# A change to a kernel

A Trainium2 kernel in Tile. Each change is traced through the code before it is run; then its result is given, and at the end why.

## The inputs

From the reference program:

~~~python
D_MODEL = 1024
BATCH = 1
SEQ = 512
DEPTH = 1
DEC_BATCH = 1
DEC_SEQ = 1024
PAST_LEN = 128
CONV_WIDTH = D_MODEL
CONV_KERNEL = 31
CONV_PAD = CONV_KERNEL // 2
SGU_WIDTH = D_MODEL
SGU_GROUPS = 8
SGU_GROUP_DIM = SGU_WIDTH // SGU_GROUPS
CHUNK = 128
RMS_EPS = 1e-6
LN_EPS = 1e-5
IN_COLS_LIST = [CONV_WIDTH, CONV_WIDTH, CONV_WIDTH, SGU_WIDTH, SGU_WIDTH, SGU_WIDTH, D_MODEL, D_MODEL]
IN_COLS = int(sum(IN_COLS_LIST))
IN_SPLITS = [int(v) for v in np.cumsum(IN_COLS_LIST)[:-1]]
kernel_name = "hybrid_conv_sgu_gated_encoder"
_first_inputs = setup_inputs
_narrow_inputs = setup_inputs
~~~

The reference program's inputs, by name, type and shape:

~~~text
x_prompt: float32 [1, 512, 1024]
x_sample: float32 [1, 1024, 1024]
c_prompt: float32 [1, 1024]
c_sample: float32 [1, 1024]
w_ada: float32 [1, 1024, 3072]
b_ada: float32 [1, 3072]
g_pre: float32 [1, 1024]
w_in: float32 [1, 1024, 8192]
conv_w: float32 [1, 31, 1024]
conv_b: float32 [1, 1024]
conv_ln_g: float32 [1, 1024]
conv_ln_b: float32 [1, 1024]
conv_proj: float32 [1, 1024, 1024]
sgu_ln_g: float32 [1, 1024]
sgu_ln_b: float32 [1, 1024]
sgu_ws: float32 [1, 8, 128, 128]
sgu_bs: float32 [1, 8, 128]
sgu_proj: float32 [1, 1024, 1024]
w_out: float32 [1, 1024, 1024]
g_post: float32 [1, 1024]
~~~

## The kernel

This version passes the check below. Parts that the changes do not touch are left out, as marked.

~~~python
from contextlib import ExitStack
import concourse.bass as bass
import concourse.tile as tile
from concourse import mybir
from concourse._compat import with_exitstack
F32 = mybir.dt.float32
F32R = mybir.dt.float32r
I32 = mybir.dt.int32
AF = mybir.ActivationFunctionType
ALU = mybir.AluOpType
P = 128
D = 1024
NK = 8
T = 512
KW = 31
PAD = 15
EXT = 16
RMS_EPS = 1e-6
LN_EPS = 1e-5
PC = {}
_o = 0
for _n, _w in (("g_pre", 8), ("b_sh", 8), ("b_sc", 8), ("conv_b", 8), ("cln_g", 8), ("cln_b", 8),
               ("sln_g", 8), ("sln_b", 8), ("conv_w", 8 * KW), ("c", 16)):
    PC[_n] = _o
    _o += _w
NPAR = _o
DEBUG = False
class Step:
    def __init__(self, src, mm, a1=None, d1=None, a2=None, d2=None, pre=None):
        self.src, self.mm, self.a1, self.d1, self.a2, self.d2, self.pre = src, mm, a1, d1, a2, d2, pre
class Chain:
# ... lines 32 to 38 stand in the diff
    big = ctx.enter_context(tc.tile_pool(name="big", bufs=2))
    ring = ctx.enter_context(tc.tile_pool(name="ring", bufs=3))
    cvp = ctx.enter_context(tc.tile_pool(name="cvp", bufs=11))
# ... lines 42 to 61 stand in the diff
        clk["dve"] += cost
    def dwait(t):
        clk["dve"] = max(clk["dve"], t)
    def rsqrt_ops(y, v, t, c):
        ops = [
            lambda: V.tensor_scalar(y.bitcast(I32), v.bitcast(I32), 1, None, op0=ALU.logical_shift_right),
            lambda: V.tensor_scalar(y.bitcast(I32), y.bitcast(I32), -1, 0x5F3759DF, op0=ALU.mult, op1=ALU.add),
            lambda: V.tensor_scalar(v, v, -0.5, None, op0=ALU.mult),
        ]
        for _ in range(3):
            ops += [
                lambda: V.tensor_mul(t, y, y),
                lambda: V.tensor_mul(t, t, v),
                lambda: V.scalar_tensor_tensor(y, in0=t, scalar=1.5, in1=y, op0=ALU.add, op1=ALU.mult),
            ]
        return [(c, f) for f in ops]
    def rstd_small(ss, n, eps, rows=P, mean=True):
        r = smp.tile([P, 4], F32, tag="r", name="r")
        t = smp.tile([P, 4], F32, tag="t", name="t")
        a, b, v = r[:rows, :n], t[:rows, :n], ss[:rows, :n]
        dv(0.2, lambda: V.tensor_scalar(v, v, 1.0 / D if mean else 1.0, eps, op0=ALU.mult, op1=ALU.add))
        for c, f in rsqrt_ops(a, v, b, 0.2):
            dv(c, f)
        return r
    prm = cst.tile([P, NPAR], F32, name="prm")
    nc.sync.dma_start(prm, par)
    def pc(n, i):
        return prm[:, PC[n] + i:PC[n] + i + 1]
    def p8(n):
        return prm[:, PC[n]:PC[n] + 8]
    ones = cst.tile([P, P], F32, name="ones")
    onem = cst.tile([P, P], F32, name="onem")
    ident = cst.tile([P, P], F32, name="ident")
    V.memset(ones, 1.0)
    V.memset(onem, 1.0 / D)
    nc.gpsimd.affine_select(out=ident, in_=ones, pattern=[[1, P]], compare_op=ALU.is_equal, fill=0.0,
                            base=0, channel_multiplier=-1)
    a_t = cst.tile([P, 2, NK], F32, name="a_t")
    s_t = cst.tile([P, 2, NK], F32, name="s_t")
    sc = cst.tile([P, NK, 2], F32, name="sc")
    G = cst.tile([P, 2, D], F32, name="G")
# ... lines 103 to 105 left out
    steps = []
    raws, whs, wls = {}, {}, {}
    def load_w(s):
        if s < len(steps):
            t = ring.tile([P, D], F32, tag="raw", name="raw")
            nc.sync.dma_start(t, steps[s].src)
            raws[s] = t
    def split_hi(s):
        if s < len(steps):
            whs[s] = ring.tile([P, D], F32R, tag="hi", name="hi")
            S.copy(whs[s], raws[s])
    def split_lo(s):
        if s < len(steps):
            wls[s] = ring.tile([P, D], F32R, tag="lo", name="lo")
            w, h, r = wls[s], whs[s], raws.pop(s)
            dv(1.14, lambda: V.tensor_sub(w, r, h.bitcast(F32)))
    bg = []
    pe_items = []
    def fill(until, n=1000):
        while clk["dve"] < until and n > 0 and bg:
            try:
                r = next(bg[0])
            except StopIteration:
                bg.pop(0)
                continue
            if r == "wait":
                return
# ... lines 133 to 138 stand in the diff
        while nxt < NK or active:
            while len(active) < 2 and nxt < NK and nxt in t.hglu:
                active.append(Chain(nxt, t.hglu[nxt], cvp.tile([P, T + 32], F32, tag="cv", name="acc")))
                nxt += 1
            if not active:
                yield "wait"
                continue
            ch = active[0]
            if len(active) > 1 and ch is last:
                ch = active[1]
            acc = ch.acc[:, :T]
            win = ch.h[:, ch.k:ch.k + T]
            w = prm[:, PC["conv_w"] + ch.j * KW + ch.k:PC["conv_w"] + ch.j * KW + ch.k + 1]
            if ch.k == 0:
                b = pc("conv_b", ch.j)
                dv(0.36, lambda: V.tensor_scalar(acc, win, w, b, op0=ALU.mult, op1=ALU.add))
            else:
                dv(0.665 if ch is not last else 0.79,
                   lambda: V.scalar_tensor_tensor(acc, in0=win, scalar=w, in1=acc, op0=ALU.mult, op1=ALU.add))
            last = ch
            ch.k += 1
            if ch.k == KW:
                active.remove(ch)
                t.acc[ch.j] = ch.acc
# ... lines 163 to 177 stand in the diff
            yield "op"
            dv(0.6, lambda: V.tensor_add(w[1], leaf(2), leaf(3)))
            yield "op"
            for j in range(4, NK):
                dv(0.6, lambda: V.tensor_add(w[j % 2], w[j % 2], leaf(j)))
                yield "op"
            dv(0.7, lambda: V.tensor_add(w[0], w[0], w[1]))
# ... lines 185 to 222 stand in the diff
            yield "op"
    def mm_cols(dst, wh, wl, act, c0, n):
        wh3 = wh.rearrange("p (k c) -> p k c", k=NK)
        wl3 = wl.rearrange("p (k c) -> p k c", k=NK)
        for k in range(NK):
            hi, lo = act[:, 0, k, c0:c0 + n], act[:, 1, k, c0:c0 + n]
            PE.matmul(dst, lhsT=wh3[:, k, :], rhs=hi, start=(k == 0), stop=False)
            PE.matmul(dst, lhsT=wh3[:, k, :], rhs=lo, start=False, stop=False)
            PE.matmul(dst, lhsT=wl3[:, k, :], rhs=hi, start=False, stop=(k == NK - 1))
    def mm_rows(banks, wh, wl, act, kc):
        wh3 = wh.rearrange("p (k c) -> p k c", k=2)
        wl3 = wl.rearrange("p (k c) -> p k c", k=2)
        order = [(kk, i) for kk in range(2) for i in range(4)]
        if kc == 3:
            order = [(kk, i) for i in range(4) for kk in range(2)]
        for kk, i in order:
            k = 2 * kc + kk
            hi, lo = act[:, 0, k, i * P:(i + 1) * P], act[:, 1, k, i * P:(i + 1) * P]
            PE.matmul(banks[i], lhsT=hi, rhs=wh3[:, kk, :], start=(k == 0), stop=False)
# ... lines 242 to 307 stand in the diff
            S.copy(hi, src["f"])
        def d():
            dv(0.62, lambda: V.tensor_sub(lo, src["f"], hi.bitcast(F32)))
        return a, d
    def tile_steps(t, nxt):
        def col_step(src, act, a1=None, d1=None, d2=None, a2=None, pre=None, cols=((0, T),), box=None):
            def mm(wh, wl):
                for i, (c0, n) in enumerate(cols):
                    b = bank()
                    mm_cols(b[:, :n], wh, wl, act(), c0, n)
                    box[i] = b
            steps.append(Step(src, mm, a1, d1, a2, d2, pre))
        acols = {"p": ((0, T),), "sa": ((0, 264), (264, 264)), "sb": ((EXT, T - EXT),)}[t.kind]
        for j in range(NK):
            bv, bg_, st = {}, {}, {}
            def a1(st=st, bg_=bg_):
                for i, (c0, n) in enumerate(acols):
                    st[i] = wk()
                    S.activation(st[i][:, :n], bg_[i][:, :n], AF.Sigmoid)
            def d1(j=j, st=st, bv=bv):
                h = cvp.tile([P, T + 32], F32, tag="cv", name="hg")
                if t.kind == "sb":
# ... lines 330 to 332 left out
                if t.kind != "sa":
                    dv(0.08, lambda: V.memset(h[:, PAD + T:2 * PAD + T], 0.0))
                for i, (c0, n) in enumerate(acols):
                    dv(0.1 + n / 1000, lambda: V.tensor_mul(h[:, PAD + c0:PAD + c0 + n], bv[i][:, :n], st[i][:, :n]))
                if t.kind == "sa":
                    dv(0.1, lambda: V.tensor_copy(hsave[:, j, 0:31], h[:, T:T + 31]))
                t.hglu[j] = h
            col_step(w_blk[j], lambda: t.h, cols=acols, box=bv)
            col_step(w_blk[8 + j], lambda: t.h, cols=acols, box=bg_, a1=a1, d1=d1)
            if j == 0:
                st_first = steps[-2]
        for h in range(2):
            banks = []
            for kc in range(4):
                def mm(wh, wl, kc=kc, banks=banks):
                    if kc == 0:
                        banks[:] = [bank() for _ in range(4)]
# ... lines 350 to 357 stand in the diff
                    for i in range(4):
                        dv(0.65, lambda: V.bn_stats(out=t.bn[:, i, h * 6:h * 6 + 6], in_=t.v[:, i, h * T:(h + 1) * T]))
                def d2(h=h):
                    if h == 0:
                        return
                    mv = smp.tile([P, 4, 2], F32, tag="mv", name="mv")
                    for i in range(4):
                        dv(0.15, lambda: V.bn_aggr(out=mv[:, i, :], in_=t.bn[:, i, :].rearrange("p (c s) -> p c s", s=6)))
                    var = smp.tile([P, 4], F32, tag="ss", name="var")
                    dv(0.1, lambda: V.tensor_copy(var, mv[:, :, 1]))
                    r = rstd_small(var, 4, LN_EPS, mean=False)
                    for i in range(4):
                        dv(0.65, lambda: V.tensor_scalar(t.v[:, i, :], t.v[:, i, :], mv[:, i, 0:1], r[:, i:i + 1],
                                                         op0=ALU.subtract, op1=ALU.mult))
                last = kc == 3
                steps.append(Step(w_v[h, kc], mm, a1 if last else None, d1 if last else None, None,
                                  d2 if last else None))
        for g in range(NK):
            b = {}
# ... lines 377 to 383 stand in the diff
            b, st, src = {}, {}, {}
            def pre(g=g, st=st):
                m = bank()
                for i in range(4):
                    PE.matmul(m[:, i * P:(i + 1) * P], lhsT=t.v[:, i, g * P:(g + 1) * P], rhs=wsT_t[:, g, :],
                              start=True, stop=True)
                st["m"] = m
                return 1.1
            def a1(b=b, st=st):
                st["z"] = wk()
                S.activation(st["z"], b[0], AF.Silu)
            def d1(g=g, st=st, src=src):
                if g == 0:
                    t.hB = new_big()
                mx = wk()
                z = st["z"]
                dv(0.66, lambda: V.scalar_tensor_tensor(
# ... lines 401 to 407 stand in the diff
                split_act(t.hB, g, src)[0]()
            def d2(g=g, src=src):
                split_act(t.hB, g, src)[1]()
            col_step(w_blk[40 + g], lambda: t.h, a1=a1, d1=d1, a2=a2, d2=d2, pre=pre, box=b)
        sg = {}
        def gB(co):
            b = {}
            def a1():
                sg[co] = wk()
                S.activation(sg[co], b[0], AF.Sigmoid)
            col_step(w_blk[56 + co], lambda: t.h, a1=a1, box=b)
        def pB(co):
            b = {}
            def d1():
# ... lines 422 to 428 stand in the diff
            gB(co)
            pB(co - 1)
        pB(7)
        def gA(co):
            b = {}
# ... lines 434 to 440 stand in the diff
            def a1():
                if j == 0:
                    t.hA = new_big()
                while t.xn <= j:
                    assert next(bg[0]) == "op", "the convolution is late"
                st["z"] = wk()
                S.activation(st["z"], b[0], AF.Silu)
                ac = t.acc[j][:, :T]
                S.activation(ac, ac, AF.Silu, bias=pc("cln_b", j), scale=pc("cln_g", j))
            def d1():
                z = st["z"]
                ac = t.acc.pop(j)[:, :T]
                dv(0.62, lambda: V.tensor_mul(z, z, ac))
                src["f"] = z
            def a2():
                split_act(t.hA, j, src)[0]()
            def d2():
                split_act(t.hA, j, src)[1]()
            col_step(w_blk[16 + j], lambda: t.h, a1=a1, d1=d1, a2=a2, d2=d2, box=b)
        for co in range(NK):
            gA(co)
        for j in range(NK):
            Z(j)
        t.z_end = len(steps)
        for co in range(NK):
            b, src = {}, {}
# ... lines 467 to 475 stand in the diff
                split_act(t.m, co, src)[0]()
            def d2(co=co, src=src):
                split_act(t.m, co, src)[1]()
            col_step(cproj[co], lambda: t.hA, d1=d1, a2=a2, d2=d2, box=b)
        for h in range(2):
            banks = []
            for kc in range(4):
                def mm(wh, wl, kc=kc, banks=banks):
                    if kc == 0:
                        banks[:] = [bank() for _ in range(4)]
                    mm_rows(banks, wh, wl, t.m, kc)
# ... lines 487 to 595 stand in the diff
    nc.sync.dma_start(bsb, bs.to_broadcast([P, D]))
    def pe_later(lag, cost, fn):
        box = {}
        def go():
            box["b"] = fn()
            box["t"] = clk["pe"]
        pe_items.append((clk["dve"] + lag, cost, go))
        return box
    def bias_gen():
        for h in range(2):
            def go(h=h):
                b = bank()
                PE.matmul(b, lhsT=ones, rhs=wsT_t[:, 4 * h:4 * h + 4, :], start=True, stop=True)
                return b
            box = pe_later(25.0, 0.86, go)
            while "b" not in box or clk["dve"] < box["t"] + 0.3:
                yield "wait"
            for i in range(4):
                gi = 4 * h + i
                dv(0.25, lambda: V.scalar_tensor_tensor(
                    bias_t[:, gi, :], in0=box["b"][:, i * P:(i + 1) * P], scalar=pc("sln_b", gi),
                    in1=bsb[:, gi * P:(gi + 1) * P], op0=ALU.mult, op1=ALU.add))
                yield "op"
    pieces = {}
    live = [0]
    def gate_load(s):
        z0 = tl[0].z_end - NK
        if s == z0 + 1:
            for n, src in (("b", b_gate), ("g", g_post)):
                pieces[n] = obp.tile([P, D], F32, tag="ob", name="gb")
                nc.sync.dma_start(pieces[n], src.to_broadcast([P, D]))
        if z0 < s < z0 + 24:
            busy = len(tl[0].acc) + live[0]
            while busy < 10 and live[0] >= 0 and gate_load.i < 16:
                i = gate_load.i
                a = cvp.tile([P, T + 32], F32, tag="cv", name="agate")
                nc.sync.dma_start(a[:, :T], w_ada[4 + i // NK, :, i % NK, :])
                pieces[i] = (a, clk["dve"] + 6.0)
# ... lines 634 to 637 left out
    def gate_gen():
        for c in range(2):
            ts_ = [wk(), wk()]
            for k in range(NK):
                while c * NK + k not in pieces or clk["dve"] < pieces[c * NK + k][1]:
                    yield "wait"
                a = pieces.pop(c * NK + k)[0][:, :T]
                live[0] -= 1
                for g in range(2):
                    w = sc[:, k, g:g + 1]
                    if k == 0:
                        dv(0.36, lambda: V.tensor_scalar(ts_[g], a, w, None, op0=ALU.mult))
                    else:
                        dv(0.665, lambda: V.scalar_tensor_tensor(ts_[g], in0=a, scalar=w, in1=ts_[g],
                                                                 op0=ALU.mult, op1=ALU.add))
                yield "op"
            boxes = []
            for g in range(2):
                def go(g=g, ts_=ts_):
                    b = bank()
                    PE.matmul(b, lhsT=ones, rhs=ts_[g], start=True, stop=True)
                    return b
                boxes.append(pe_later(0.5, 0.86, go))
            for g in range(2):
                box = boxes[g]
                while "b" not in box or clk["dve"] < box["t"] + 0.3:
                    yield "wait"
                o = G[:, g, c * T:(c + 1) * T]
                dv(0.65, lambda: V.tensor_add(o, box["b"], pieces["b"][:, c * T:(c + 1) * T]))
                dv(0.65, lambda: V.tensor_mul(o, o, pieces["g"][:, c * T:(c + 1) * T]))
                yield "op"
    clk["pe"] = clk["dve"] = 0.0
    bg.append(bias_gen())
    n = len(steps)
    for s in range(n + 1):
        p = steps[s - 1] if s > 0 else None
        st = steps[s] if s < n else None
        if DEBUG and (s % 8 == 0  or (s+24)%88==0):
            tt = tl[[i for i in range(3) if firsts[i] <= s][-1]] if s < n else tl[-1]
            print(s, s - firsts[tl.index(tt)], "pe %.1f dve %.1f" % (clk["pe"], clk["dve"]), len(bg), len(tt.acc), tt.xn)
        if s in firsts:
            bg.append(conv_gen(tl[firsts.index(s)]))
        gate_load(s)
        if s == tl[0].z_end - NK + 1:
            bg.append(gate_gen())
        for it in list(pe_items):
            if it[0] <= clk["pe"]:
                pe_items.remove(it)
                it[2]()
                clk["pe"] += it[1]
        pe0 = clk["pe"]
        if st is not None:
            if st.pre:
                clk["pe"] += st.pre()
            clk["pe"] += 5.15
        pe1 = clk["pe"]
        if p is not None and p.a1:
            p.a1()
        split_hi(s + 2)
        fill(pe0 + 0.5)
        if p is not None and p.d1:
            dwait(pe0 + 0.7)
            p.d1()
        if p is not None and p.a2:
            p.a2()
        fill(pe1 - 1.5, 2)
        split_lo(s + 2)
        if p is not None and p.d2:
            p.d2()
        if st is not None:
            st.mm(whs.pop(s), wls.pop(s))
        load_w(s + 4)
# ... lines 710 to 717 stand in the diff
    def cols(v):
        return v.reshape(8, 128).T
    def blocks(w):
# ... lines 721 to 726 stand in the diff
    par = np.concatenate([cols(f["g_pre"][0]), cols(b_ada[0:1024]), cols(b_ada[1024:2048]), cols(f["conv_b"][0]),
                          cols(f["conv_ln_g"][0]), cols(f["conv_ln_b"][0]), cols(f["sgu_ln_g"][0]),
                          cols(f["sgu_ln_b"][0]), conv_w, c2], axis=1)
# ... lines 730 to 735 stand in the diff
        wsT=f["sgu_ws"][0].transpose(2, 0, 1),
        bs=f["sgu_bs"][0].reshape(1, 1024), b_gate=b_ada[2048:3072].reshape(1, 1024),
        g_post=f["g_post"][0].reshape(1, 1024),
    )
    return {k: np.ascontiguousarray(v) for k, v in out.items()}
def kernel(**inputs):
    import numpy as _np
    import concourse.bacc as _bacc
    import concourse.tile as _tile
    from concourse import mybir as _mybir
    from concourse.bass_utils import run_bass_kernel_spmd as _run
    lay = _layout(_np, inputs)
    nc = _bacc.Bacc("TRN2", target_bir_lowering=False, num_devices=1)
    arrays, args = {}, []
    for name in _INS:
        a = lay[name]
        arrays[f"in_{name}_dram"] = a
        args.append(nc.dram_tensor(f"in_{name}_dram", a.shape, _mybir.dt.from_np(a.dtype), kind="ExternalInput").ap())
    for i, (shape, dtype) in enumerate(_OUTS):
        dt = _mybir.dt.from_np(_np.dtype(dtype))
        args.append(nc.dram_tensor(f"out_{i}_dram", shape, dt, kind="ExternalOutput").ap())
    with _tile.TileContext(nc) as tc:
        layer_kernel(tc, *args)
    r = _run(nc, [arrays], core_ids=[0])
    got = tuple(r.results[0][f"out_{i}_dram"] for i in range(len(_OUTS)))
    return got[0].reshape(1, 512, 1024), got[1].reshape(1, 1024, 1024)
~~~

## The check

Each version is built for the chip and then run in the instruction-level simulator with its race detector on. The run must end, and the outputs must be finite and agree with the reference within bounds. A version can fail by a data race, a semaphore race, a deadlock, NaN or inf, wrong values, a read of memory that it has not written, or a refusal by the build. The simulator fills memory that was never written with NaN and refuses most reads of bytes that still belong to an earlier tile. Tile gives a tile its slot at its first write; tiles of one tag take their slots in the order in which the code first writes them, while other ready work may be reordered; a deadlock over slots is found when the kernel is built.

## Change 1, to the kernel above

~~~diff
--- before.py
+++ after.py
@@ -32,7 +32,7 @@
     def __init__(self, j, h, acc):
         self.j, self.h, self.acc, self.k = j, h, acc, 0
 @with_exitstack
-def layer_kernel(ctx: ExitStack, tc, x_p, x_s, par, w_blk, w_v, cproj, sproj, w_out, w_ada, wsT, bs,
+def layer_kernel(ctx: ExitStack, tc, x_p, x_s, xt_p, xt_a, xt_b, par, w_blk, w_v, cproj, sproj, w_out, w_ada, wsT, bs,
                  b_gate, g_post, y_p, y_s):
     nc = tc.nc
     cst = ctx.enter_context(tc.tile_pool(name="cst", bufs=1))
@@ -42,20 +42,22 @@
     xyp = ctx.enter_context(tc.tile_pool(name="xyp", bufs=1))
     wkp = ctx.enter_context(tc.tile_pool(name="wkp", bufs=10))
     obp = ctx.enter_context(tc.tile_pool(name="obp", bufs=2))
-    smp = ctx.enter_context(tc.tile_pool(name="smp", bufs=4))
+    smp = ctx.enter_context(tc.tile_pool(name="smp", bufs=3))
     ps = ctx.enter_context(tc.tile_pool(name="ps", bufs=8, space=bass.MemoryType.PSUM))
     ctx.enter_context(tc.manual_schedule())
     V, S, PE = nc.vector, nc.scalar, nc.tensor
     def bank():
         return ps.tile([P, T], F32, tag="b", name="b")
     def wk(n=T):
-        return wkp.tile([P, n], F32, tag="wk", name="wk")
+        return wkp.tile([P, T + EXT], F32, tag="wk", name="wk")[:, :n]
     def new_big():
         return big.tile([P, 2, NK, T + EXT], F32R, tag="big", name="big")
-    def xslot():
-        return xyp.tile([P, 4, D], F32, tag="X", name="X")
+    def xslot(w=T):
+        return xyp.tile([P, NK, w], F32, tag="X", name="X")
+    def tok(t):
+        return t.rearrange("p (i h) d -> p i (h d)", i=4)
     def yslot():
-        return xyp.tile([P, 4, D], F32, tag="Y", name="Y")
+        return xyp.tile([P, NK, T], F32, tag="Y", name="Y")
     clk = {"pe": 0.0, "dve": 0.0}
     def dv(cost, fn):
         fn()
@@ -133,6 +135,51 @@
             n -= 1
     class Tile:
         pass
+    def bcast_mean(src, w):
+        box = {}
+        def go():
+            box["b"] = []
+            for c0, n in ((0, T), (T, w - T)):
+                if n > 0:
+                    b = bank()[:, :n]
+                    PE.matmul(b, lhsT=onem, rhs=src[:, c0:c0 + n], start=True, stop=True)
+                    box["b"].append(b)
+            box["t"] = clk["pe"]
+        pe_items.append((clk["dve"] + 0.3, 0.86, go))
+        while "b" not in box or clk["dve"] < box["t"] + 0.3:
+            yield "wait"
+        return box["b"]
+    def sum_squares(src, w, pre=None):
+        q, sq = [], {}
+        def add(j):
+            dv(0.62, lambda: V.tensor_add(q[j % 2], q[j % 2], sq.pop(j)))
+        for j in range(NK):
+            if pre is not None:
+                pre(j)
+            sq[j] = wk(w)
+            S.activation(sq[j], src(j), AF.Square)
+            yield "op"
+            if j < 2:
+                q.append(sq.pop(j))
+            elif j > 2:
+                add(j - 1)
+                yield "op"
+        add(NK - 1)
+        yield "op"
+        dv(0.75, lambda: V.tensor_add(q[0], q[0], q[1]))
+        yield "op"
+        return q[0]
+    def rstd_bcast(q, w, eps):
+        b = yield from bcast_mean(q, w)
+        v, y, tt = wk(w), wk(w), wk(w)
+        for i, bi in enumerate(b):
+            dv(0.62 if i == 0 else 0.1,
+               lambda: V.tensor_scalar(v[:, i * T:i * T + bi.shape[1]], bi, eps, None, op0=ALU.add))
+        yield "op"
+        for c, f in rsqrt_ops(y, v, tt, 0.7):
+            dv(c, f)
+            yield "op"
+        return y
     def conv_gen(t):
         active = []
         nxt, last = 0, None
@@ -163,15 +210,6 @@
                 del t.hglu[ch.j]
             yield "op"
         acc = [t.acc[j][:, :T] for j in range(NK)]
-        def pe_bcast(src):
-            box = {}
-            def go():
-                b = bank()
-                PE.matmul(b, lhsT=onem, rhs=src, start=True, stop=True)
-                box["b"] = b
-                box["t"] = clk["pe"]
-            pe_items.append((clk["dve"] + 0.5, 0.86, go))
-            return box
         def tree(leaf):
             w = [wk(), wk()]
             dv(0.6, lambda: V.tensor_add(w[0], leaf(0), leaf(1)))
@@ -185,38 +223,11 @@
             yield "op"
             return w[0]
         s_ = yield from tree(lambda j: acc[j])
-        box = pe_bcast(s_)
-        while "b" not in box or clk["dve"] < box["t"] + 0.3:
-            yield "wait"
-        sq = {}
-        for j in range(NK):
-            dv(0.65, lambda: V.tensor_sub(acc[j], acc[j], box["b"]))
-            sq[j] = wk()
-            S.activation(sq[j], acc[j], AF.Square)
-            if j % 2 and j > 2:
-                if j == 3:
-                    q0, q1 = wk(), wk()
-            yield "op"
-            if j == 3:
-                q = [sq[0], sq[1]]
-                dv(0.6, lambda: V.tensor_add(q[0], sq[0], sq[2]))
-                yield "op"
-            if j >= 4:
-                dv(0.6, lambda: V.tensor_add(q[(j - 1) % 2], q[(j - 1) % 2], sq[j - 1]))
-                yield "op"
-        dv(0.7, lambda: V.tensor_add(q[1], q[1], sq[7]))
-        yield "op"
-        dv(0.7, lambda: V.tensor_add(q[0], q[0], q[1]))
-        box = pe_bcast(q[0])
-        yield "op"
-        while "b" not in box or clk["dve"] < box["t"] + 0.3:
-            yield "wait"
-        v, y, tt = wk(), wk(), wk()
-        dv(0.6, lambda: V.tensor_scalar(v, box["b"], LN_EPS, None, op0=ALU.add))
-        yield "op"
-        for c, f in rsqrt_ops(y, v, tt, 0.7):
-            dv(c, f)
-            yield "op"
+        mean = yield from bcast_mean(s_, T)
+        def center(j):
+            dv(0.65, lambda: V.tensor_sub(acc[j], acc[j], mean[0]))
+        q = yield from sum_squares(lambda j: acc[j], T, center)
+        y = yield from rstd_bcast(q, T, LN_EPS)
         for j in range(NK):
             dv(0.6, lambda: V.tensor_mul(acc[j], acc[j], y))
             t.xn = j + 1
@@ -242,66 +253,27 @@
             PE.matmul(banks[i], lhsT=hi, rhs=wl3[:, kk, :], start=False, stop=False)
             PE.matmul(banks[i], lhsT=lo, rhs=wh3[:, kk, :], start=False, stop=(k == NK - 1))
     def prep_load(t):
-        t.x = xslot()
-        nc.sync.dma_start(t.x, t.xin.rearrange("(i p) d -> p i d", p=P))
-        if t.ext is not None:
-            t.xe = [wk(), wk()]
-            for h in range(2):
-                nc.sync.dma_start(t.xe[h][:EXT, :], t.ext[:, h * T:(h + 1) * T])
-    def prep_stats(t):
-        t.ss = smp.tile([P, 4], F32, tag="ss", name="ss")
-        junk = [wk(), wk()]
-        if t.ext is not None:
-            t.se = smp.tile([P, 4], F32, tag="ss", name="se")
-            for h in range(2):
-                S.activation(junk[h][:EXT, :], t.xe[h][:EXT, :], AF.Square,
-                             accum_out=t.se[:EXT, h:h + 1])
-        t.s2 = smp.tile([P, 8], F32, tag="s2", name="s2")
-        for i in range(4):
-            for h in range(2):
-                S.activation(junk[h], t.x[:, i, h * T:(h + 1) * T], AF.Square,
-                             accum_out=t.s2[:, h * 4 + i:h * 4 + i + 1])
-    def prep_norm(t):
-        dv(0.15, lambda: V.tensor_add(t.ss, t.s2[:, 0:4], t.s2[:, 4:8]))
-        r = rstd_small(t.ss, 4, RMS_EPS)
-        for i in range(4):
-            dv(0.65, lambda: V.tensor_scalar(t.x[:, i, :], t.x[:, i, :], r[:, i:i + 1], None, op0=ALU.mult))
-        if t.ext is not None:
-            dv(0.1, lambda: V.tensor_add(t.se[:EXT, 2:3], t.se[:EXT, 0:1], t.se[:EXT, 1:2]))
-            re = rstd_small(t.se[:, 2:3], 1, RMS_EPS, rows=EXT)
-            for e in t.xe:
-                dv(0.4, lambda: V.tensor_scalar(e[:EXT, :], e[:EXT, :], re[:EXT, 0:1], None, op0=ALU.mult))
-    def prep_tr(t, ks):
-        for k in ks:
-            b = bank()
-            for i in range(4):
-                PE.transpose(b[:, i * P:(i + 1) * P], t.x[:, i, k * P:(k + 1) * P], ident)
-            t.tr[k] = b
-    def prep_tr_ext(t):
-        b = bank()
+        t.x = xslot(t.w)
+        nc.sync.dma_start(t.x, t.xt)
+    def prep_gen(t):
+        w = t.w
+        q = yield from sum_squares(lambda k: t.x[:, k, :], w)
+        y = yield from rstd_bcast(q, w, RMS_EPS)
+        t.h = new_big()
+        def lo(k):
+            dv(0.68, lambda: V.scalar_tensor_tensor(
+                t.h[:, 1, k, :w], in0=t.x[:, k, :], scalar=s_t[:, t.g, k:k + 1], in1=t.h[:, 0, k, :w].bitcast(F32),
+                op0=ALU.add, op1=ALU.subtract))
         for k in range(NK):
-            PE.transpose(b[:, k * EXT:(k + 1) * EXT], t.xe[k // 4][:EXT, (k % 4) * P:(k % 4 + 1) * P], ident[:EXT, :EXT])
-        t.tre = b
-    def prep_mod(t, ks):
-        for k in ks:
-            b = t.tr.pop(k)
-            a, s = a_t[:, t.g, k:k + 1], s_t[:, t.g, k:k + 1]
-            hi = t.h[:, 0, k, 0:T]
-            S.activation(hi, b, AF.Identity, bias=s, scale=a)
-            f = wk()
-            dv(0.65, lambda: V.tensor_scalar(f, b, a, s, op0=ALU.mult, op1=ALU.add))
-            dv(0.65, lambda: V.tensor_sub(t.h[:, 1, k, 0:T], f, hi.bitcast(F32)))
-    def prep_mod_ext(t):
-        b3 = t.tre[:, :NK * EXT].rearrange("p (k e) -> p k e", k=NK)
-        f = wk()
-        f3 = f[:, :NK * EXT].rearrange("p (k e) -> p k e", k=NK)
-        hi, lo = t.h[:, 0, :, T:T + EXT], t.h[:, 1, :, T:T + EXT]
-        dv(0.3, lambda: V.tensor_tensor(out=f3, in0=b3, in1=a_t[:, t.g, :].unsqueeze(2).to_broadcast([P, NK, EXT]),
-                                        op=ALU.mult))
-        dv(0.3, lambda: V.tensor_tensor(out=f3, in0=f3, in1=s_t[:, t.g, :].unsqueeze(2).to_broadcast([P, NK, EXT]),
-                                        op=ALU.add))
-        S.copy(hi, f3)
-        dv(0.3, lambda: V.tensor_sub(lo, f3, hi.bitcast(F32)))
+            dv(0.68, lambda: V.scalar_tensor_tensor(t.x[:, k, :], in0=t.x[:, k, :], scalar=a_t[:, t.g, k:k + 1],
+                                                    in1=y, op0=ALU.mult, op1=ALU.mult))
+            S.activation(t.h[:, 0, k, :w], t.x[:, k, :], AF.Identity, bias=s_t[:, t.g, k:k + 1])
+            yield "op"
+            if k > 0:
+                lo(k - 1)
+                yield "op"
+        lo(NK - 1)
+        yield "op"
     def split_act(dst, k, src):
         hi, lo = dst[:, 0, k, 0:T], dst[:, 1, k, 0:T]
         def a():
@@ -350,8 +322,8 @@
                     mm_rows(banks, wh, wl, t.h, kc)
                 def a1(h=h, banks=banks):
                     if h == 0:
-                        t.v = xslot()
-                        t.bn = smp.tile([P, 4, 12], F32, tag="bn", name="bn")
+                        t.v = tok(xslot())
+                        t.bn = smp.tile([P, 4, 12], F32, tag="bn", name="bn", bufs=1)
                     for i in range(4):
                         S.activation(t.v[:, i, h * T:(h + 1) * T], banks[i], AF.Gelu_apprx_tanh)
                 def d1(h=h):
@@ -377,7 +349,7 @@
             def a1(g=g, b=b):
                 if g == 0:
                     t.u = yslot()
-                S.activation(uv(t.u, g), b[0], AF.Gelu_apprx_tanh)
+                S.activation(t.u[:, g, :], b[0], AF.Gelu_apprx_tanh)
             col_step(w_blk[24 + g], lambda: t.h, a1=a1, box=b)
         t.hB = None
         for g in range(NK):
@@ -401,7 +373,7 @@
                     mx.rearrange("p (i q) -> p i q", i=4), in0=st["m"].rearrange("p (i q) -> p i q", i=4),
                     scalar=pc("sln_g", g), in1=bias_t[:, g:g + 1, :].to_broadcast([P, 4, P]),
                     op0=ALU.mult, op1=ALU.add))
-                dv(0.6, lambda: V.tensor_mul(z, z, uv(t.u, g)))
+                dv(0.6, lambda: V.tensor_mul(z, z, t.u[:, g, :]))
                 dv(0.7, lambda: V.tensor_mul(mx, mx, z))
                 src["f"] = mx
             def a2(g=g, src=src):
@@ -422,7 +394,7 @@
                 if co == 0:
                     t.mB = xslot()
                 s_ = sg.pop(co)
-                dv(0.62, lambda: V.tensor_mul(uv(t.mB, co), b[0], s_))
+                dv(0.62, lambda: V.tensor_mul(t.mB[:, co, :], b[0], s_))
             col_step(sproj[co], lambda: t.hB, d1=d1, box=b)
         gB(0)
         for co in range(1, NK):
@@ -434,7 +406,7 @@
             def a1():
                 if co == 0:
                     t.sA = yslot()
-                S.activation(uv(t.sA, co), b[0], AF.Sigmoid)
+                S.activation(t.sA[:, co, :], b[0], AF.Sigmoid)
             col_step(w_blk[48 + co], lambda: t.h, a1=a1, box=b)
         def Z(j):
             b, st, src = {}, {}, {}
@@ -467,9 +439,9 @@
             def d1(co=co, b=b, src=src):
                 if co == 0:
                     t.m = new_big()
-                m = uv(t.mB, co)
+                m = t.mB[:, co, :]
                 f = wk()
-                dv(0.66, lambda: V.tensor_mul(f, b[0], uv(t.sA, co)))
+                dv(0.66, lambda: V.tensor_mul(f, b[0], t.sA[:, co, :]))
                 dv(0.7, lambda: V.tensor_add(f, f, m))
                 src["f"] = f
             def a2(co=co, src=src):
@@ -487,109 +459,168 @@
                 def a1(h=h, kc=kc, banks=banks):
                     if kc == 3:
                         if h == 0:
-                            t.o = yslot()
-                            t.q = [smp.tile([P, 4], F32, tag="q", name="q") for _ in range(2)]
+                            t.o = tok(yslot())
+                            t.q = smp.tile([P, 2, 4], F32, tag="q", name="q")
                         junk = wk()
                         for i in range(4):
-                            S.activation(junk, banks[i], AF.Square, accum_out=t.q[h][:, i:i + 1])
+                            S.activation(junk, banks[i], AF.Square, accum_out=t.q[:, h, i:i + 1])
                             if h == 0:
                                 S.copy(t.o[:, i, 0:T], banks[i])
                 def d1(h=h, kc=kc, banks=banks):
+                    if kc == 3 and h == 0:
+                        bg.insert(0, out_gain(t))
                     if kc == 3 and h == 1:
+                        if nxt is None:
+                            out_last(t, banks)
+                            return
                         for i in range(4):
-                            out_block(t, i, banks[i])
+                            dv(0.66, lambda: V.tensor_mul(t.o[:, i, T:D], banks[i], G[:, t.g, T:D]))
+                        bg.insert(0, out_gen(t))
                 steps.append(Step(w_out[h, kc], mm, a1, d1))
+        o0 = len(steps) - 8
         if nxt is not None:
-            o0 = len(steps) - 8
-            def hook(i, fn):
-                steps[o0 + i].extra = fn
-            hook(1, lambda: prep_load(nxt))
-            hook(4, lambda: (prep_stats(nxt), prep_norm(nxt)))
-            def h5():
-                nxt.h = new_big()
-                prep_tr(nxt, range(0, 2))
-                prep_mod(nxt, range(0, 2))
-            hook(5, h5)
-            hook(6, lambda: (prep_tr(nxt, range(2, 5)), prep_mod(nxt, range(2, 5))))
-            def h7():
-                prep_tr(nxt, range(5, 8))
-                prep_mod(nxt, range(5, 8))
-                if nxt.ext is not None:
-                    prep_tr_ext(nxt)
-                    prep_mod_ext(nxt)
-            hook(7, h7)
-    def uv(t, i):
-        return t[:, i // 2, (i % 2) * T:(i % 2) * T + T]
-    def out_block(t, i, b1):
+            def start():
+                prep_load(nxt)
+                nxt.t0 = clk["pe"] + 4.0
+            steps[o0].extra = start
+            steps[o0 + 1].extra = lambda: bg.append(prep_gen(nxt))
+            steps[o0 + 7].flush = True
+        else:
+            steps[o0].extra = lambda: out_load(t)
+    def out_load(t):
+        t.xr = tok(xslot())
+        for i in range(4):
+            nc.sync.dma_start(t.xr[:, i, :], t.xin[i * P:(i + 1) * P, :])
+    def out_gain(t):
+        for i in range(4):
+            dv(0.6, lambda: V.tensor_mul(t.o[:, i, 0:T], t.o[:, i, 0:T], G[:, t.g, 0:T]))
+            yield "op"
+    def out_rstd(t, i0, n):
         ss = smp.tile([P, 4], F32, tag="ss", name="ss")
-        dv(0.1, lambda: V.tensor_add(ss[:, 0:1], t.q[0][:, i:i + 1], t.q[1][:, i:i + 1]))
-        r = rstd_small(ss, 1, RMS_EPS)
-        ob = obp.tile([P, D], F32, tag="ob", name="ob")
-        nc.sync.dma_start(ob, t.xin[i * P:(i + 1) * P, :])
-        o0 = t.o[:, i, 0:T]
-        f = wk()
-        dv(0.66, lambda: V.scalar_tensor_tensor(o0, in0=o0, scalar=r[:, 0:1], in1=G[:, t.g, 0:T],
-                                                op0=ALU.mult, op1=ALU.mult))
-        dv(0.66, lambda: V.scalar_tensor_tensor(f, in0=b1, scalar=r[:, 0:1], in1=G[:, t.g, T:D],
-                                                op0=ALU.mult, op1=ALU.mult))
-        dv(0.6, lambda: V.tensor_add(ob[:, 0:T], ob[:, 0:T], o0))
-        dv(0.6, lambda: V.tensor_add(ob[:, T:D], ob[:, T:D], f))
-        nc.sync.dma_start(t.yout[i * P:(i + 1) * P, :], ob)
+        dv(0.1, lambda: V.tensor_add(ss[:, :n], t.q[:, 0, i0:i0 + n], t.q[:, 1, i0:i0 + n]))
+        return rstd_small(ss, n, RMS_EPS)
+    def out_add(t, i, r):
+        dv(1.2, lambda: V.scalar_tensor_tensor(t.xr[:, i, :], in0=t.o[:, i, :], scalar=r, in1=t.xr[:, i, :],
+                                               op0=ALU.mult, op1=ALU.add))
+        nc.sync.dma_start(t.yout[i * P:(i + 1) * P, :], t.xr[:, i, :])
+    def out_gen(t):
+        out_load(t)
+        t0 = clk["pe"] + 5.0
+        r = out_rstd(t, 0, 4)
+        yield "op"
+        while clk["dve"] < t0:
+            yield "wait"
+        for i in range(4):
+            out_add(t, i, r[:, i:i + 1])
+            yield "op"
+    def out_last(t, banks):
+        for i0 in (0, 2):
+            for i in (i0, i0 + 1):
+                V.tensor_mul(t.o[:, i, T:D], banks[i], G[:, t.g, T:D])
+            r = out_rstd(t, i0, 2)
+            for i in (i0, i0 + 1):
+                out_add(t, i, r[:, i - i0:i - i0 + 1])
     tl = []
-    for kind, g, xin, ext, yout in (("p", 0, x_p, None, y_p), ("sa", 1, x_s[0:T], x_s[T:T + EXT], y_s[0:T]),
-                                    ("sb", 1, x_s[T:2 * T], None, y_s[T:2 * T])):
+    for kind, g, xin, xt, yout in (("p", 0, x_p, xt_p, y_p), ("sa", 1, x_s[0:T], xt_a, y_s[0:T]),
+                                   ("sb", 1, x_s[T:2 * T], xt_b, y_s[T:2 * T])):
         t = Tile()
-        t.kind, t.g, t.xin, t.ext, t.yout = kind, g, xin, ext, yout
-        t.hglu, t.acc, t.tr, t.xn = {}, {}, {}, 0
+        t.kind, t.g, t.xin, t.xt, t.yout, t.w = kind, g, xin, xt, yout, xt.shape[2]
+        t.hglu, t.acc, t.xn = {}, {}, 0
         tl.append(t)
     firsts = []
     for i, t in enumerate(tl):
         firsts.append(len(steps))
         tile_steps(t, tl[i + 1] if i + 1 < 3 else None)
-    prep_load(tl[0])
-    ada = [None] * 6
+    t0 = tl[0]
+    t0.x = xslot()
+    for h in range(2):
+        nc.sync.dma_start(t0.x[:, 4 * h:4 * h + 4, :], t0.xt[:, 4 * h:4 * h + 4, :])
     abig = big.tile([P, 2, NK, T], F32, tag="big", name="abig")
-    for c in (0, 2):
-        ada[c] = [abig[:, c // 2, k, :] for k in range(NK)]
-        nc.sync.dma_start(abig[:, c // 2], w_ada[c])
     ay = yslot()
-    ada[1] = [uv(ay, k) for k in range(NK)]
-    nc.sync.dma_start(ay.rearrange("p a d -> p (a d)"), w_ada[1].rearrange("p k c -> p (k c)"))
-    ada[3] = []
+    ada = {0: abig[:, 0], 2: abig[:, 1], 1: ay}
+    for c in (0, 2, 1):
+        for h in range(2):
+            nc.sync.dma_start(ada[c][:, 4 * h:4 * h + 4, :], w_ada[c, :, 4 * h:4 * h + 4, :])
+    acv = []
     for k in range(NK):
         a = cvp.tile([P, T + 32], F32, tag="cv", name="ada3")
         nc.sync.dma_start(a[:, :T], w_ada[3, :, k, :])
-        ada[3].append(a[:, :T])
+        acv.append(a[:, :T])
     for s in range(3):
         load_w(s)
-    S.activation(sc, prm[:, PC["c"]:PC["c"] + 16].rearrange("p (k g) -> p k g", g=2), AF.Silu)
-    prep_stats(tl[0])
-    prep_norm(tl[0])
-    tl[0].h = new_big()
-    modr = [wk() for _ in range(4)]
-    prep_tr(tl[0], range(0, 3))
-    for c in (0, 2, 1, 3):
+    cs = prm[:, PC["c"]:PC["c"] + 16].rearrange("p (k g) -> p k g", g=2)
+    sc4 = smp.tile([P, NK, 4], F32, tag="sc4", name="sc4", bufs=1)
+    sc4r = smp.tile([P, NK, 4], F32R, tag="sc4r", name="sc4r", bufs=1)
+    V.memset(sc4, 0.0)
+    S.activation(sc, cs, AF.Silu)
+    S.copy(sc4[:, :, 0:2], sc)
+    S.copy(sc4r[:, :, 0:2], sc)
+    V.tensor_sub(sc4r[:, :, 2:4], sc, sc4r[:, :, 0:2].bitcast(F32))
+    sq = []
+    b_ss = bank()
+    for k in range(NK):
+        q = wk()
+        S.activation(q, t0.x[:, k, :], AF.Square)
+        PE.matmul(b_ss, lhsT=onem, rhs=q, start=(k == 0), stop=(k == NK - 1))
+    modr = [None] * 4
+    t0.h = new_big()
+    def mod_rows(c):
         b = bank()
-        for k in range(NK):
-            PE.matmul(b[0:2, :], lhsT=sc[:, k, :], rhs=ada[c][k], start=(k == 0), stop=(k == NK - 1))
-        S.copy(modr[c][0:2, :], b[0:2, :])
+        if c in (0, 2):
+            for k in range(NK):
+                PE.matmul(b[0:4, :], lhsT=sc4[:, k, :], rhs=ada[c][:, k, :], start=(k == 0), stop=(k == NK - 1))
+        else:
+            for k0 in range(0, NK, 2):
+                hi = ring.tile([P, 2, T], F32R, tag="hi", name="ahi")
+                lo = ring.tile([P, 2, T], F32R, tag="lo", name="alo")
+                if c == 1:
+                    S.copy(hi, ada[c][:, k0:k0 + 2, :])
+                    V.tensor_sub(lo, ada[c][:, k0:k0 + 2, :], hi.bitcast(F32))
+                else:
+                    for i in range(2):
+                        S.copy(hi[:, i, :], acv[k0 + i])
+                        V.tensor_sub(lo[:, i, :], acv[k0 + i], hi[:, i, :].bitcast(F32))
+                for i in range(2):
+                    k = k0 + i
+                    PE.matmul(b[0:4, :], lhsT=sc4r[:, k, :], rhs=hi[:, i, :], start=(k == 0), stop=False)
+                    PE.matmul(b[0:4, :], lhsT=sc4r[:, k, :], rhs=lo[:, i, :], start=False, stop=(k == NK - 1))
+        modr[c] = wk()
+        S.copy(modr[c][0:4, :], b[0:4, :])
+    mod_rows(0)
+    mod_rows(2)
+    v0, y0, tt0 = wk(), wk(), wk()
+    V.tensor_scalar(v0, b_ss, RMS_EPS, None, op0=ALU.add)
+    for c, f in rsqrt_ops(y0, v0, tt0, 0.7):
+        f()
+    for k in range(NK):
+        V.tensor_mul(t0.x[:, k, :], t0.x[:, k, :], y0)
+    mod_rows(1)
+    mod_rows(3)
     mt = bank()
     for j in range(16):
-        PE.transpose(mt[:, 2 * j:2 * j + 2], modr[j // 4][0:2, (j % 4) * P:(j % 4 + 1) * P], ident[0:2, 0:2])
-    bsc1 = smp.tile([P, 8], F32, tag="s2", name="bsc1")
+        PE.transpose(mt[:, 4 * j:4 * j + 4], modr[j // 4][0:4, (j % 4) * P:(j % 4 + 1) * P], ident[0:4, 0:4])
+    mts = smp.tile([P, 2, NK, 4], F32, tag="mts", name="mts", bufs=1)
+    mtg = smp.tile([P, 2, 2, NK], F32, tag="mtg", name="mtg", bufs=1)
+    S.copy(mts.rearrange("p m k f -> p (m k f)"), mt[:, 0:64])
+    bsc1 = smp.tile([P, 8], F32, tag="s2", name="bsc1", bufs=1)
     V.tensor_scalar(bsc1, p8("b_sc"), 1.0, None, op0=ALU.add)
-    mt3 = mt[:, 0:32].rearrange("p (m k g) -> p m k g", m=2, g=2)
     for g in range(2):
-        V.tensor_tensor(out=s_t[:, g, :], in0=mt3[:, 0, :, g], in1=p8("b_sh"), op=ALU.add)
-        V.tensor_tensor(out=a_t[:, g, :], in0=mt3[:, 1, :, g], in1=bsc1, op=ALU.add)
+        V.tensor_tensor(out=mtg[:, g], in0=mts[:, :, :, g], in1=mts[:, :, :, 2 + g], op=ALU.add)
+        V.tensor_tensor(out=s_t[:, g, :], in0=mtg[:, g, 0, :], in1=p8("b_sh"), op=ALU.add)
+        V.tensor_tensor(out=a_t[:, g, :], in0=mtg[:, g, 1, :], in1=bsc1, op=ALU.add)
         V.tensor_mul(a_t[:, g, :], a_t[:, g, :], p8("g_pre"))
     split_hi(0)
     split_lo(0)
-    split_hi(1)
-    split_lo(1)
-    prep_mod(tl[0], range(0, 3))
-    prep_tr(tl[0], range(3, 8))
-    prep_mod(tl[0], range(3, 8))
+    for k in range(NK):
+        a, s_ = a_t[:, 0, k:k + 1], s_t[:, 0, k:k + 1]
+        hi = t0.h[:, 0, k, 0:T]
+        S.activation(hi, t0.x[:, k, :], AF.Identity, bias=s_, scale=a)
+        f = wk()
+        V.tensor_scalar(f, t0.x[:, k, :], a, s_, op0=ALU.mult, op1=ALU.add)
+        V.tensor_sub(t0.h[:, 1, k, 0:T], f, hi.bitcast(F32))
+        if k == 3:
+            split_hi(1)
+            split_lo(1)
     load_w(3)
     bsb = obp.tile([P, D], F32, tag="ob", name="bsb")
     nc.sync.dma_start(wsT_t, wsT)
@@ -710,8 +741,11 @@
         if st is not None and getattr(st, "extra", None):
             st.extra()
         fill(pe1 + 0.4)
+        if st is not None and getattr(st, "flush", False):
+            for r in bg.pop():
+                assert r == "op", "the next tile's input is late"
         dwait(pe0 + 0.5)
-_INS = ["x_p", "x_s", "par", "w_blk", "w_v", "cproj", "sproj", "w_out", "w_ada", "wsT", "bs", "b_gate", "g_post"]
+_INS = ["x_p", "x_s", "xt_p", "xt_a", "xt_b", "par", "w_blk", "w_v", "cproj", "sproj", "w_out", "w_ada", "wsT", "bs", "b_gate", "g_post"]
 _OUTS = [((512, 1024), "float32"), ((1024, 1024), "float32")]
 def _layout(np, i):
     f = {k: np.asarray(v) for k, v in i.items()}
@@ -721,6 +755,8 @@
         return w.reshape(8, 128, -1, 128).transpose(2, 1, 0, 3).reshape(-1, 128, 1024)
     def halves(w):
         return w.reshape(4, 2, 128, 2, 512).transpose(3, 0, 2, 1, 4).reshape(2, 4, 128, 1024)
+    def chan(x):
+        return x.T.reshape(8, 128, -1).transpose(1, 0, 2)
     b_ada = f["b_ada"][0]
     conv_w = f["conv_w"][0].reshape(31, 8, 128).transpose(2, 1, 0).reshape(128, 248)
     c2 = np.stack([f["c_prompt"][0], f["c_sample"][0]]).reshape(2, 8, 128).transpose(2, 1, 0).reshape(128, 16)
@@ -730,6 +766,7 @@
     w_in = f["w_in"][0]
     out = dict(
         x_p=f["x_prompt"][0], x_s=f["x_sample"][0], par=par,
+        xt_p=chan(f["x_prompt"][0]), xt_a=chan(f["x_sample"][0][:528]), xt_b=chan(f["x_sample"][0][512:]),
         w_blk=blocks(w_in), w_v=halves(w_in[:, 4096:5120]),
         cproj=blocks(f["conv_proj"][0]), sproj=blocks(f["sgu_proj"][0]), w_out=halves(f["w_out"][0]),
         w_ada=f["w_ada"][0].reshape(8, 128, 6, 512).transpose(2, 1, 0, 3),
~~~

### Trace

1. Hunks in order.
- Signature: adds `xt_p, xt_a, xt_b`.
- Pools: `smp` goes from 4 to 3 buffers. `wk` slots widen to 528. `X` becomes `[P, NK, w]`, `Y` becomes `[P, NK, T]`, and `tok` views them as `[P, 4, 1024]`.
- New generators `bcast_mean`, `sum_squares` and `rstd_bcast` use tags `wk` and `b`. `conv_gen` now uses them.
- The row-layout prep and its PE transposes go. `prep_gen` normalises a channel-major x and writes `t.h`.
- `uv` indexing becomes `[:, co, :]`. `bn` gets `bufs=1`. `q` becomes `[P,2,4]`.
- The output path becomes `out_gain`, `out_gen`, `out_last`, with `xr` in tag `X`.
- The prologue gets `sc4`, `sc4r`, `mod_rows`, `mts`, `mtg`. The main loop gets `flush`. The layout gets `chan`.

2. Space, in bytes per partition.
- `cst`: prm 328·4 = 1312, three 512 tiles = 1536, a_t, s_t and sc 192, G 8192. `wsT_t`, `bias_t` and `hsave` are declared in left-out lines; their uses imply 4096 + 4096 + 992. Sum 20416.
- `big` 2·33792 = 67584; `ring` 9·4096 = 36864; `cvp` 11·2176 = 23936; X 16896; Y 16384; `wkp` 10·2112 = 21120; `obp` 8192.
- `smp` with 32-byte rounding: ss, r, t, mv, q at 3·32 each = 480, bn 192, s2 32, sc4 128, sc4r 128, mts 256, mtg 128 = 1344.
- Total 212736. The Trainium skill gives about 208 KiB usable on trn2, which is 212992. The margin is 256 bytes, resting on the implied sizes.

3. Layout. `chan` gives channel k·128+p at `[p, k, token]`, the same split as `blocks` and `cols`. `xt_a` takes tokens 0–527 (w = 528) and `xt_b` takes 512–1023. For "sa", the columns `(0, 264), (264, 264)` end at 528, and `prep_gen` writes `:w` of both halves. No unwritten tail is read.

4. `sum_squares` by trips: j = 0 and 1 fill `q`; j = 2 only stores `sq[2]`; j = 3 adds 2; j = 7 adds 6; then `add(NK - 1)` adds 7 and `q[0]` takes `q[1]`. All eight squares count once. `onem` holds 1/D, so the result is the mean, and `eps` follows. For w = 528 the loop yields banks of 512 and 16 columns, copied to `v[:, 0:512]` and `v[:, 512:528]`. Each DVE instruction has one PSUM input.

5. `prep_gen` values: x becomes x·a·y, hi is its rounding after adding s, and lo is `(x + s) - hi`. `lo(k-1)` follows hi k-1 in code, and `lo(NK - 1)` closes the last. The arithmetic matches the old modulation.

6. Prologue shift and scale rows.
- For c = 0 and 2, `V.memset(sc4, 0.0)` covers columns 2:4, so rows 2 and 3 are finite zeros.
- For c = 1 and 3, `sc4r` columns 0:2 are hi and 2:4 are lo, both written before use. hi and lo of the weights accumulate in one group, `start=(k == 0)` to the last lo matmul.
- Transposes write `mt[:, 4j:4j+4]`, j = 0..15, filling the 64 columns that `S.copy` reads. Index 4j+f is (m, k, f), with j // 8 = m. `mts[..., g] + mts[..., 2 + g]` sums hi and lo parts from SBUF, so two PSUM operands never meet.
- Does restarting each transpose spoil earlier columns? `first_mm` clears bits, not data, as the Trainium skill says of PSUM, and nothing accumulates there.

7. Slots of `X` and `Y`.
- X: x, v, mB, nxt.x, xr, next v. At step o0, cproj 7's `p.d1` (last read of mB) comes before `st.extra()`, so `prep_load` follows it. `flush` at o0+7 emits every remaining read of nxt.x. The next v comes about 20 steps later, after four `out_add`s at the front of `bg`.
- Y: sA's last read is in cproj 7's d1, and `t.o` starts at o0+4. Its last read is in `out_gen`, before the next `t.u`.

8. `big` has two slots. At nxt.h the live tile is `t.m`; hA's last matmul was issued at step o0-1. In the prologue abig and t0.h are two. `ring` hi/lo: eight half-pairs pass through three slots, each consumed by its matmuls before the next pair needs one.

9. `wk` and banks. In the prologue, v0, y0, tt0 and four modr make seven, below ten. In the loop, sums hold about four, gate sums two, step temporaries two. Banks: w_out h=0 holds 4 plus 2 for the broadcast, so 6 of 8. The h=0 banks are last read in a1 at o0+4, before that step's mm takes four more.

10. Can `flush` meet "wait" or an empty `bg`?
- Take step o0+1 as time 0. DVE reaches about 1.84 after `split_lo`; six adds bring it to 5.56, past 5.55. The last 0.75 add runs at o0+2, so the matmul item is queued there and issued at o0+3. No "wait" remains by o0+7.
- The work left at o0+3 is about 0.72 + 8.4 + 10.9, plus 2.4 for `out_gain`. Steps o0+3 to o0+7 absorb about 4.2 + 3.5 + 12. Some 2.7 remains at the flush, so `prep_gen` is still last in `bg` and `bg.pop()` takes it.
- For tile 0, `gate_gen` stands ahead. Its 25 or so units must fit in the spare of Z and cproj, about 35; a spill of a few units still leaves steps for the broadcast.

11. Is G written before `out_gain` reads `G[:, t.g, 0:T]` at o0+4? The c = 0 half needs about 13 units after `gate_gen` starts, near z0+1. Sixteen steps separate them, so that half is emitted first. Column half T:D is read only at o0+8 or by the last tile.

12. Output. `t.o[:, i, 0:T]` is multiplied by G in `out_gain`, queued ahead of `out_gen`, and all four finish in the fills after o0+4. For the last tile, `out_load` runs at o0 and `out_last` in the final d1. `t.q[:, 0, ...]` and `t.q[:, 1, ...]` are both written by accumulators before `out_rstd`. The result r·(o·G) + x equals the old formula.

13. Weighing. No certain fault appears. The riskiest new access is the load of `xr` into the single `X` slot, closed by the flush loop `for r in bg.pop()`, which emits all reads of nxt.x first. Residual risk lies in the 256-byte space margin and the clock-model asserts. The forecast is that the version passes.

Verdict before the run: it passes the check (chance of passing: 83 in 100).

### Result

The version passed the check.

## Why change 1 passed

A near version was refused by the build:

~~~text
ValueError: Not enough space for pool "smp" with 4 kb per partition, max_allocated=0 in MemoryType.SB. There was 1.375 kb per partition left
  Pool allocated at kernel.py:45
  line 795, in kernel: layer_kernel(tc, *args)
~~~

From that version to this one:

~~~diff
--- before.py
+++ after.py
@@ -43,5 +43,5 @@
     wkp = ctx.enter_context(tc.tile_pool(name="wkp", bufs=10))
     obp = ctx.enter_context(tc.tile_pool(name="obp", bufs=2))
-    smp = ctx.enter_context(tc.tile_pool(name="smp", bufs=4))
+    smp = ctx.enter_context(tc.tile_pool(name="smp", bufs=3))
     ps = ctx.enter_context(tc.tile_pool(name="ps", bufs=8, space=bass.MemoryType.PSUM))
     ctx.enter_context(tc.manual_schedule())
@@ -324,5 +324,5 @@
                     if h == 0:
                         t.v = tok(xslot())
-                        t.bn = smp.tile([P, 4, 12], F32, tag="bn", name="bn")
+                        t.bn = smp.tile([P, 4, 12], F32, tag="bn", name="bn", bufs=1)
                     for i in range(4):
                         S.activation(t.v[:, i, h * T:(h + 1) * T], banks[i], AF.Gelu_apprx_tanh)
@@ -550,6 +550,6 @@
         load_w(s)
     cs = prm[:, PC["c"]:PC["c"] + 16].rearrange("p (k g) -> p k g", g=2)
-    sc4 = smp.tile([P, NK, 4], F32, tag="sc4", name="sc4")
-    sc4r = smp.tile([P, NK, 4], F32R, tag="sc4r", name="sc4r")
+    sc4 = smp.tile([P, NK, 4], F32, tag="sc4", name="sc4", bufs=1)
+    sc4r = smp.tile([P, NK, 4], F32R, tag="sc4r", name="sc4r", bufs=1)
     V.memset(sc4, 0.0)
     S.activation(sc, cs, AF.Silu)
@@ -600,8 +600,8 @@
     for j in range(16):
         PE.transpose(mt[:, 4 * j:4 * j + 4], modr[j // 4][0:4, (j % 4) * P:(j % 4 + 1) * P], ident[0:4, 0:4])
-    mts = smp.tile([P, 2, NK, 4], F32, tag="mts", name="mts")
-    mtg = smp.tile([P, 2, 2, NK], F32, tag="mtg", name="mtg")
+    mts = smp.tile([P, 2, NK, 4], F32, tag="mts", name="mts", bufs=1)
+    mtg = smp.tile([P, 2, 2, NK], F32, tag="mtg", name="mtg", bufs=1)
     S.copy(mts.rearrange("p m k f -> p (m k f)"), mt[:, 0:64])
-    bsc1 = smp.tile([P, 8], F32, tag="s2", name="bsc1")
+    bsc1 = smp.tile([P, 8], F32, tag="s2", name="bsc1", bufs=1)
     V.tensor_scalar(bsc1, p8("b_sc"), 1.0, None, op0=ALU.add)
     for g in range(2):
~~~

Space in SBUF was the tightest place. The near version's message asks 4 kb for `smp` where 1.375 kb, 1408 bytes, is left. With 32-byte slots the printed shapes give exactly that request. Tags ss, r, t, mv and q take 5·32 = 160 bytes per buffer. Tags bn (192), s2 (32), sc4 (128), sc4r (128), mts (256) and mtg (128) take 864. At `bufs=4` that is 4·1024 = 4096.

The passing lines keep three buffers for the five small tags and give the six others `bufs=1`: 480 + 864 = 1344, which fits 1408 with 64 bytes over. Neither edit alone is enough: `bufs=3` everywhere needs 3072, and four buffers with the `bufs=1` overrides needs 1504.

One buffer each is safe. The five prologue tiles are each allocated once, in the prologue. `t.bn` of a tile is last read in the `bn_aggr` calls of `d2`, long before the next tile's `bn_stats`.

The rule, that all pools open together must fit the partition, comes from the message; the skill page gives only about 208 KiB usable.

On a chip. No chip run of this version is shown, and a pass in the simulator leaves that open.

The trace in hindsight. Step 2 decided it: its `smp` sum of 1344 is right. Steps 2 and 13 err in the margin: "The margin is 256 bytes" should be 1408 − 1344 = 64. The trace's other pools leave 1600, so 192 bytes more are taken than it counted; whether by the left-out `cst` lines or by the builder's limit is not shown.

Step 11 errs: "Sixteen steps separate them". From `tl[0].z_end - NK + 1` to o0+4, which is `z_end` + 12, there are 19.

Step 2 rested on left-out lines, step 9 on rough counts of live tiles, and steps 10 and 11 on estimates of the clock. The pass settles that the space fits and that the "late" asserts hold.

To carry over. When a change widens tiles or adds tags in a nearly full SBUF, multiply each tag's padded size by its own `bufs`, one-time prologue tiles included, and compare the sum with the bytes left.
